# A change to a kernel

A Trainium2 kernel in raw Bass. Each change is traced through the code before it is run; then its result is given, and at the end why.

## The inputs

From the reference program:

~~~python
D_MODEL = 1024
BATCH = 1
SEQ = 1024
DEPTH = 1
HEAD_DIM = 64
N_Q_HEADS = 8
N_KV_HEADS = 2
Q_PER_KV = N_Q_HEADS // N_KV_HEADS
ATTN_WIDTH = N_Q_HEADS * HEAD_DIM
KV_WIDTH = N_KV_HEADS * HEAD_DIM
WINDOW = 128
ATTN_BLOCK = WINDOW
CONV_WIDTH = D_MODEL // 2
CONV_KERNEL = 31
MIX_WIDTH = ATTN_WIDTH + CONV_WIDTH
IN_WIDTH = ATTN_WIDTH + 2 * KV_WIDTH + 2 * CONV_WIDTH
N_EXPERTS = 32
TOP_K = 4
D_EXPERT = D_MODEL
SWIGLU_LIMIT = 7.0
SWIGLU_ALPHA = 1.702
EXPERT_BLOCK = 128
RMS_EPS = 1e-5
LN_EPS = 1e-5
kernel_name = "hymba_conformer_swa_sink_moe"
_drawn_inputs = setup_inputs
def setup_inputs(seed: int = 0) -> dict:
    key = jax.random.key(seed)
    ks = jax.random.split(key, 24)
    f32 = jnp.float32
    def nrm(k, shape, scale):
        return jax.random.normal(k, shape, f32) * scale
    L = DEPTH
    return {
        "x": nrm(ks[0], (BATCH, SEQ, D_MODEL), 1.0),
        "g_mix": 1.0 + nrm(ks[1], (L, D_MODEL), 0.02),
        "w_in": nrm(ks[2], (L, D_MODEL, IN_WIDTH), D_MODEL ** -0.5),
        "b_in": nrm(ks[3], (L, IN_WIDTH), 0.02),
        "sinks": nrm(ks[4], (L, N_Q_HEADS), 0.5),
        "w_dw": nrm(ks[5], (L, CONV_KERNEL, CONV_WIDTH), CONV_KERNEL ** -0.5),
        "b_dw": nrm(ks[6], (L, CONV_WIDTH), 0.02),
        "ln_g": 1.0 + nrm(ks[7], (L, CONV_WIDTH), 0.02),
        "ln_b": nrm(ks[8], (L, CONV_WIDTH), 0.02),
        "g_attn_out": 1.0 + nrm(ks[9], (L, ATTN_WIDTH), 0.02),
        "g_conv_out": 1.0 + nrm(ks[10], (L, CONV_WIDTH), 0.02),
        "w_out": nrm(ks[11], (L, MIX_WIDTH, D_MODEL), MIX_WIDTH ** -0.5),
        "b_out": nrm(ks[12], (L, D_MODEL), 0.02),
        "g_ffn": 1.0 + nrm(ks[13], (L, D_MODEL), 0.02),
        "w_router": nrm(ks[14], (L, D_MODEL, N_EXPERTS), D_MODEL ** -0.5),
        "b_router": nrm(ks[15], (L, N_EXPERTS), 0.01),
        "w1": nrm(ks[16], (L, N_EXPERTS, D_MODEL, 2 * D_EXPERT), D_MODEL ** -0.5),
        "b1": nrm(ks[17], (L, N_EXPERTS, 2 * D_EXPERT), 0.02),
        "w2": nrm(ks[18], (L, N_EXPERTS, D_EXPERT, D_MODEL), D_EXPERT ** -0.5),
        "b2": nrm(ks[19], (L, N_EXPERTS, D_MODEL), 0.02),
        "g_final": 1.0 + nrm(ks[20], (D_MODEL,), 0.02),
    }
def setup_inputs(seed=0):
    import zlib
    import numpy as np
    out = dict(_drawn_inputs(seed))
    spreads = {}
    factors = {'sinks': 4.76, 'b_router': 2.713, 'b1': 6.849, 'b2': 7.955, 'g_final': 2.95}
    for name, (base, spread) in spreads.items():
        noise = np.random.default_rng([zlib.crc32(name.encode()), seed]).standard_normal(out[name].shape)
        drawn = base * np.exp(spread * noise) if base else spread * noise
        out[name] = __import__('jax').numpy.asarray(drawn.astype(out[name].dtype))
    for name, factor in factors.items():
        out[name] = (out[name] * factor).astype(out[name].dtype)
    return out
~~~

## The kernel

This version passes the check below. Parts that the changes do not touch are left out, as marked.

~~~python
import concourse.bass as bass
from concourse import mybir
from contextlib import ExitStack
F32 = mybir.dt.float32
F16 = mybir.dt.float16
BF16 = mybir.dt.bfloat16
U32 = mybir.dt.uint32
I32 = mybir.dt.int32
ALU = mybir.AluOpType
ACT = mybir.ActivationFunctionType
AXX = mybir.AxisListType.X
P = 128
SEQ = 1024
D = 1024
T = SEQ // P
KC = D // P
HEADS, KV, HD = 8, 2, 64
GROUP = HEADS // KV
CW = 512
CT = CW // P
TAPS = 31
NE, TOPK = 32, 4
HALF = 512
# ... lines 24 to 29 left out
ITEM_ROWS = 256
WIDTHS = (64, 96, 128, 160, 192, 224, 256)
ITEMS = NE + SEQ * TOPK // ITEM_ROWS
EXTRA = ITEMS - NE
DVE_TOKENS = 704
PARTS = 3
GLU_EVERY = 22
XR = 6
FEW = 16
SPARE = ITEM_ROWS
DVE_SPLIT = 2304
W_SCALE, X_SCALE = 64.0, 16.0
Z_SCALE = W_SCALE * X_SCALE
# ... lines 43 to 46 left out
PARAMS = {}
# ... lines 48 to 50 left out
    PARAMS[_name] = (_at, _at + _n)
    _at += _n
N_PARAMS = _at
CONSTS = {}
# ... lines 55 to 58 left out
    CONSTS[_name] = (_at, _at + _n)
    _at += _n
N_CONSTS = _at
def hymba_layer_kernel(nc, x, w_units, w_kv, params, rows, b_v, b_router, w_router, b1, b2, consts, table0, zeros, out):
    h_rows = nc.dram_tensor("h_rows", (SEQ + SPARE, D), F32, kind="Internal").ap()
    y_rows = nc.dram_tensor("y_rows", (SEQ + SPARE, D), F32, kind="Internal").ap()
    table = nc.dram_tensor("slot_table", (NE * SEQ, 2), U32, kind="Internal").ap()
    ctx = ExitStack()
    with ctx:
        def sem(name):
            return ctx.enter_context(nc.semaphore(name))
        raw = ctx.enter_context(nc.sbuf_tensor("raw", [P, RING, UNIT], F32))
        whi = ctx.enter_context(nc.sbuf_tensor("whi", [P, RING, UNIT], F16))
        wlo = ctx.enter_context(nc.sbuf_tensor("wlo", [P, RING, UNIT], F16))
        KB = 256
        arena = ctx.enter_context(nc.sbuf_tensor("arena", [P, 111 * KB + 192], F32))
        ps = ctx.enter_context(nc.psum_tensor("ps", [P, 8, HALF], F32))
        def view(word, shape, dt=F32):
            n = 1
            for s in shape:
                n *= s
            words = n * (4 if dt in (F32, U32, I32) else 2) // 4
            v = arena[:, int(word):int(word) + words]
            if dt != F32:
                v = v.bitcast(dt)
            if len(shape) == 2:
                v = v.rearrange("p (a b) -> p a b", a=shape[0])
            if len(shape) == 3:
                v = v.rearrange("p (a b c) -> p a b c", a=shape[0], b=shape[1])
            return v
        A, B, C, DD, G, E, K = 0, 32 * KB, 56 * KB, 65 * KB, 81 * KB, 93 * KB, 101 * KB
        u_hi = view(A, (KC, SEQ), F16)
        u_lo = view(A + 16 * KB, (KC, SEQ), F16)
        q_t = view(B, (GROUP, SEQ))
        k_t = view(B + 16 * KB, (SEQ,))
        v_sb = view(B + 20 * KB, (T, P))
        cu = [view(C, (TAPS - 1 + SEQ,)), view(C + TAPS - 1 + SEQ, (TAPS - 1 + SEQ,)),
# ... lines 96 to 103 stand in the diff
        mix_hi = view(A, (2 * CT, SEQ), F16)
        mix_lo = view(A + 16 * KB, (2 * CT, SEQ), F16)
        prob = view(G, (2, GROUP, 2 * P))
        prob_t = view(G + 8 * KB, (2, HALF))
        sq = view(E, (CT, HALF))
        heads = [view(C, (CT, HALF)), view(DD, (CT, HALF))]
        xr = view(B, (XR, D))
        h_sb = view(DD, (2, D))
        b_out = view(G, (D,))
        g_ffn = view(G + 4 * KB, (D,))
        ht_hi = view(G + 8 * KB, (KC, P), F16)
        ht_lo = view(G + 10 * KB, (KC, P), F16)
        b2_sb = view(E, (D,))
# ... lines 117 to 136 left out
        idx_all = view(DD + 10 * KB, (ITEMS, 2, 2), U32)
# ... lines 138 to 150 left out
        cs = {}
        cs_all = small((CONSTS["band"][0],))
# ... lines 153 to 155 left out
        pr = small((N_PARAMS,))
        par = {name: pr[:, a:b] for name, (a, b) in PARAMS.items()}
        ident_b = small((P,), BF16)
        before_b = small((P,), BF16)
        ones_b = small((P,), BF16)
# ... lines 161 to 163 left out
        neg_sinks = small((HEADS,))
        ss1, rs1, ss2, rs2, ss3, rs3 = (small((T,)) for _ in range(6))
        nm, dsk, rsum, esum, rden, mxs = (small((2, GROUP)) for _ in range(6))
        bv_sb = view(E + 6 * KB, (P,))
        br_sb = small((NE,))
# ... lines 169 to 176 left out
        oh = view(E + 6 * KB, (2, TOPK, NE))
        gk = view(E + 7 * KB, (TOPK, NE))
        gates_g = small((NE,))
        posb = small((NE,))
        slf = small((TOPK,))
        slots = view(DD + 13 * KB, (T, TOPK), U32)
        pay = view(DD + 13 * KB + 32, (T, TOPK * 2), U32)
        mb = view(DD + 13 * KB + 96, (T, NE), BF16)
        gt_sb = view(E + 7.5 * KB, (P,))
        cnt, xe, st, en = (small((1,)) for _ in range(4))
        itm = view(DD + 14 * KB, (4, ITEMS))
        mt, rr, t1 = (view(DD + 15 * KB + 64 * i, (EXTRA,)) for i in range(3))
        items = view(DD + 12 * KB, (4, ITEMS), I32)
# ... lines 190 to 196 stand in the diff
        x_sq, x_rs, x_nd, x_tr, u_hd, u_ld = (sem(n) for n in ("x_squared", "x_rstd", "x_normed", "x_transposed", "u_hi_done", "u_lo_done"))
        proj, ev_a, ev_d = sem("proj_done"), sem("proj_read_act"), sem("proj_read_dve")
        tap_d, tap_p, tap_m = sem("taps_dve"), sem("taps_pool"), sem("tap_products_pool")
        mean_pe, sub_d, vsq_a, var_pe, ve_d, root_a, rstd_d = (sem(n) for n in ("mean_done", "centred", "centred_squared", "var_done", "var_copied", "root_done", "rstd_done"))
        y_d, sgm_a, z_p, s_d, csq_a, ms_pe, mse_d, m_d, mhi_a, mlo_p = (sem(n) for n in (
            "ln_scaled", "swish_sigmoid", "ln_affine", "swish_done", "branch_squared", "meansq_done", "meansq_copied", "branch_normed", "mix_hi_done", "mix_lo_done"))
        sc_pe, mx_d, nm_d, dsk_d, exp_a, den_d, rden_d, pn_p, pt_pe, pta, ptd, ot_pe, og_a = (sem(n) for n in (
            "scores_done", "row_max", "neg_max", "sink_shift", "exp_done", "denominator", "rden", "probs_normed", "probs_transposed", "prob_t_act", "prob_t_dve", "heads_done", "heads_read"))
        rows_in = sem("residual_consts")
        r_in, xr_in, xb_p, out_pe, x2_d, x2sq, rs2_p, h_d, tr_pe, hth, htl = (sem(n) for n in (
            "route_consts", "xr_loaded", "xb_done", "out_done", "x2_done", "x2_squared", "x2_rstd", "h_done", "h_transposed", "ht_hi_done", "ht_lo_done"))
        h_st, acc_st = [sem(f"h_stored{i}") for i in range(2)], [sem(f"acc_stored{i}") for i in range(XR)]
        xr_s = [sem(f"xr_loaded{i}") for i in range(XR)]
        rt_pe, ra, ea, gt_pe, rc, gb_pe, acc_d, scat = (sem(n) for n in (
            "router_done", "route_step", "gate_exp", "gates_transposed", "gates_t_copied", "gate_bias_done", "acc_done", "slots_stored"))
        rb = sem("slot_step")
        init = sem("tables_initialised")
        cnt_pe, it_d, st_pe, row_pe, items_ready = (sem(n) for n in ("counts_done", "item_step", "starts_done", "item_rows_done", "items_ready"))
        b1_in, b1_t, idx_in, lists_ready, clr = sem("b1_loaded"), sem("b1_tables"), sem("lists_loaded"), sem("lists_ready"), sem("expert_cleared")
        used, xt_ready, xt_hd, t_done = (sem(n) for n in ("units_used", "xt_ready", "xt_hi_done", "rows_transposed"))
        ig, is_, xg_in = sem("idx_gather"), sem("idx_scatter"), [sem("rows_gathered0"), sem("rows_gathered1")]
        dch, sig_a, ahi_a, yd, ysc = sem("dve_expert_step"), sem("sigmoid_done"), sem("act_hi_done"), sem("y_done"), [sem("y_scattered0"), sem("y_scattered1")]
        f_in = [sem(f"final_loaded{i}") for i in range(6)]
        gf_in, f_sq, f_rs, f_d, f_st = (sem(n) for n in ("g_final_loaded", "final_squared", "final_rstd", "final_done", "final_stored"))
# ... lines 221 to 272 left out
        def item_lo_pool(e, i, v):
            e.wait_ge(hi_done, i * ITEM_UNITS + (MIX_UNITS + v + 1))
            after_waits(e)
            split_lo_pool(e, i * ITEM_UNITS + (MIX_UNITS + v + 1), v % RING, DVE_SPLIT, UNIT)
# ... lines 277 to 291 stand in the diff
                    wait_split(e, u - RING)
                if u == 3:
                    e.dma_start(raw[:, slot, 0:KV_UNIT], w_kv).then_inc(raw_full[slot], 16)
# ... lines 295 to 305 stand in the diff
            for u in range(3, 8):
                load_unit(u)
            e.wait_ge(ot_pe, 2 * T)
            e.dma_start(b_out, rows[1]).then_inc(rows_in, 16)
            e.dma_start(g_ffn, rows[2]).then_inc(rows_in, 16)
            def load_residual(t):
                if t >= XR:
                    e.wait_ge(acc_st[t % XR], 16 * (t // XR))
                e.dma_start(xr[:, t % XR, :], x[t * P:(t + 1) * P, :]).then_inc(xr_s[t % XR], 16)
# ... lines 315 to 325 left out
                e.dma_start(raw[:, v % RING, :], w_units[MIX_UNITS - 1 + v]).then_inc(raw_full[v % RING], 16)
            for t in range(T + 3):
                if t + 2 < T:
                    load_residual(t + 2)
# ... lines 330 to 335 stand in the diff
                if t >= 3:
                    e.wait_ge(acc_d, 2 * (t - 2))
                    e.dma_start(y_rows[(t - 3) * P:(t - 2) * P, :], xr[:, (t - 3) % XR, :]).then_inc(acc_st[(t - 3) % XR], 16)
            def item_weights(i, expert, first=0):
                for v in range(first, ITEM_UNITS):
                    for s in (hi_done, lo_dve, lo_pool):
# ... lines 342 to 351 stand in the diff
                for k in range(NE, ITEMS):
                    row = e.value_load(items_flat[0:1, ITEMS + k:ITEMS + k + 1], min_val=0, max_val=(NE - 1) * SEQ + 3 * ITEM_ROWS)
                    src = table[bass.ds(row, ITEM_ROWS), :].rearrange("(b p) w -> p b w", p=P)
                    e.dma_start(idx_all[:, k, :, :], src).then_inc(idx_in, 16)
                e.wait_ge(idx_in, 32 + 16 * EXTRA)
                e.sem_inc(lists_ready, 1)
            with e.Else():
                e.wait_ge(idx_in, 32)
# ... lines 360 to 364 left out
            e.wait_ge(items_ready, 1)
# ... lines 366 to 371 left out
            e.dma_start(g_final, rows[3]).then_inc(gf_in, 16)
# ... lines 373 to 384 left out
            e.wait_ge(f_st, 16 * T)
        @block.tensor
        def _(e):
            def product(out_ap, l_hi, l_lo, r_hi, r_lo, start, stop):
# ... lines 389 to 402 stand in the diff
                slot = u % RING
                wait_split(e, u)
                for tile in range(4 if u < 3 else 1):
                    for half in range(2):
# ... lines 407 to 410 left out
                        for k in range(KC):
                            at = k * wide + tile * P
                            toks = slice(half * HALF, (half + 1) * HALF)
                            last = product(ps[:, 4 + n % 4, :], whi[:, slot, at:at + P], wlo[:, slot, at:at + P],
                                           u_hi[:, k, toks], u_lo[:, k, toks], k == 0, k == KC - 1)
                        last.then_inc(proj, 1)
                        n += 1
            for quad in range(2):
                e.wait_ge(*proj_reader(n - 4))
                for tt in range(4):
                    t = quad * 4 + tt
                    for k in range(KC):
                        at = k * 256 + P
                        toks = slice(t * P, (t + 1) * P)
                        last = product(ps[:, 4 + n % 4, tt * P:(tt + 1) * P], u_hi[:, k, toks], u_lo[:, k, toks],
                                       whi[:, 0, at:at + P], wlo[:, 0, at:at + P], k == 0, k == KC - 1)
                last.then_inc(proj, 1)
                n += 1
            def channel_mean(bank, src, done):
                for j in range(CT):
                    last = e.matmul(ps[:, bank, :], mean_w, src[:, j, :], start=(j == 0), stop=(j == CT - 1))
                last.then_inc(done, 1)
            def scores(n):
# ... lines 434 to 440 left out
                for j in range(GROUP):
# ... lines 442 to 444 left out
                    last = e.matmul(dst, ident_b, band_b[:, lo:2 * P], start=False, stop=True)
# ... lines 446 to 491 left out
            def out_half(t, half):
# ... lines 493 to 502 left out
                for c in range(2 * CT):
                    at = c * HALF
                    last = product(ps[:, 2 * (t % 2) + half, :], mix_hi[:, c, toks], mix_lo[:, c, toks],
                                   whi[:, slot, at:at + HALF], wlo[:, slot, at:at + HALF], c == 0, c == 2 * CT - 1)
                last.then_inc(out_pe, 1)
            def h_t(t):
# ... lines 509 to 514 left out
                for k in range(KC):
                    last = e.transpose(ps[:, 4 + k // 4, (k % 4) * P:(k % 4 + 1) * P],
                                       h_sb[:, t % 2, k * P:(k + 1) * P], cs["ident"])
                last.then_inc(tr_pe, 1)
            def router(t):
# ... lines 520 to 523 left out
                else:
                    e.wait_ge(rc, t)
                for k in range(KC):
                    last = product(ps[:, 6, 0:NE], ht_hi[:, k, :], ht_lo[:, k, :], wr_hi[:, k, :], wr_lo[:, k, :],
                                   k == 0, k == KC - 1)
                last.then_inc(rt_pe, 1)
            def positions(t):
                e.wait_ge(ra, 11 * (t + 1))
                for s in range(t):
                    e.matmul(ps[:, 6, NE:2 * NE], ones_b, mb[:, s, :], start=(s == 0), stop=False)
                e.matmul(ps[:, 6, NE:2 * NE], before_b, mb[:, t, :], start=(t == 0), stop=True)
                e.transpose(ps[0:NE, 6, P:2 * P], gates_g, cs["ident"]).then_inc(gt_pe, 1)
            def gate_bias(t, half):
                e.wait_ge(rc, t + 1)
                if t == 0 and half == 0:
# ... lines 539 to 547 stand in the diff
                    branch_meansq(3)
                if t == 1:
                    e.wait_ge(r_in, 32)
                if 1 <= t <= T:
                    h_t(t - 1)
                if 2 <= t <= T + 1:
                    positions(t - 2)
                if 3 <= t:
                    gate_bias(t - 3, 0)
                if t < T:
                    out_half(t, 1)
                if 3 <= t:
# ... lines 560 to 573 stand in the diff
                                       xg[:, block, k * P:(k + 1) * P], cs["ident"])
                return last
            def transpose_rows(i, n):
                e.wait_ge(xg_in[0], i * 16 + 32)
                e.wait_ge(xg_in[1], i * 16 + 32)
# ... lines 579 to 582 left out
            def up(u, width):
                slot, pair = u % RING, 2 * (u % 2)
                for tile in range(4):
                    for k in range(KC):
                        at = k * HALF + tile * P
                        last = product(ps[:, pair + tile // 2, (tile % 2) * ITEM_ROWS:(tile % 2) * ITEM_ROWS + width],
                                       whi[:, slot, at:at + P], wlo[:, slot, at:at + P],
                                       xt_hi[:, k, 0:width], xt_lo[:, k, 0:width], k == 0, k == KC - 1)
                last.then_inc(used, 1)
# ... lines 592 to 609 left out
            def down(half, blk, first, last_k):
                slot = (W1_UNITS + half) % RING
                for k in range(first, last_k):
                    at = k * HALF
                    toks = slice(blk * P, (blk + 1) * P)
                    last = product(ps[:, 4 + 2 * half + blk, :], act_hi[:, k, toks], act_lo[:, k, toks],
# ... lines 616 to 639 left out
            e.wait_ge(items_ready, 1)
            last_item = e.value_load(items_flat[0:1, W_LAST:W_LAST + 1], min_val=NE - 1, max_val=ITEMS - 1)
# ... lines 642 to 645 left out
            rows_t(0, 4).then_inc(t_done, 1)
            with e.Fori(0, last_item) as i:
                item(i, False)
            item(last_item, True)
# ... lines 650 to 662 stand in the diff
                    src = ps[:, 2 * ((t - 1) % 2):2 * ((t - 1) % 2) + 2, :].rearrange("p a (k c) -> p (a k) c", c=P)
                    e.activation(u_hi[:, :, (t - 1) * P:t * P], src, ACT.Copy).then_inc(u_hd, 1)
                if t in (3, 5, 7):
                    mixer_split(e, (3, 5, 7).index(t))
            products = [(c, k) for c in range(CT) for k in range(1, TAPS)]
            def tap_products(ms):
                for m in ms:
# ... lines 670 to 672 left out
                    if m == 0:
                        e.wait_ge(setup, 5)
                    if m >= PARTS:
                        before = products[m - PARTS]
                        e.wait_ge(tap_p, before[0] * TAPS + before[1] + 1)
                    e.activation(tap_part[:, m % PARTS, :], cu[c][:, DVE_TOKENS + k:SEQ + k], ACT.Copy,
                                 scale=par["w_dw"][:, c * TAPS + k:c * TAPS + k + 1]).then_inc(tap_m, 1)
            for n in range(26):
# ... lines 681 to 683 left out
                if n < 16 and n % 4 < 2:
# ... lines 685 to 687 left out
                    e.activation(sg[:, gi % 2, :], bank, ACT.Sigmoid, scale=1.0 / Z_SCALE,
                                 bias=par["b_gate"][:, n // 4:n // 4 + 1]).then_inc(ev_a, 1)
# ... lines 690 to 824 left out
            e.wait_ge(items_ready, 1)
            last_item = e.value_load(items_flat[0:1, W_LAST:W_LAST + 1], min_val=NE - 1, max_val=ITEMS - 1)
            e.wait_ge(t_done, 1)
            e.activation(xt_hi[:, :, 0:P], ps[:, 4:6, :].rearrange("p a (k c) -> p (a k) c", c=P), ACT.Copy, scale=X_SCALE).then_inc(xt_hd, 1)
# ... lines 829 to 831 left out
            for t in range(T):
# ... lines 833 to 835 left out
                e.activation(xg[:, t % 2, :], fin[:, t % 6, :], ACT.Square, accum_out=ss3[:, t:t + 1]).then_inc(f_sq, 1)
        @block.vector
        def _(e):
# ... lines 839 to 841 left out
            def u_lo_part(t):
                e.wait_ge(u_hd, t + 1)
                src = ps[:, 2 * (t % 2):2 * (t % 2) + 2, :].rearrange("p a (k c) -> p (a k) c", c=P)
                e.tensor_tensor(u_lo[:, :, t * P:(t + 1) * P], src, u_hi[:, :, t * P:(t + 1) * P], ALU.subtract).then_inc(u_ld, 1)
# ... lines 846 to 854 stand in the diff
                if t in (3, 5, 7):
# ... lines 856 to 861 stand in the diff
            def glu_tile(c):
                for half in range(2):
                    e.wait_ge(proj, 4 * c + 3 + half)
                    e.wait_ge(ev_a, 2 * c + half + 1)
                    e.scalar_tensor_tensor(out=cu[c][:, TAPS - 1 + half * HALF:TAPS - 1 + (half + 1) * HALF],
                                           in0=ps[:, 4 + (4 * c + 2 + half) % 4, :], scalar=par["b_a"][:, c:c + 1],
                                           in1=sg[:, half, :], op0=ALU.add, op1=ALU.mult).then_inc(ev_d, 1)
                e.wait_ge(ev_d, 2 * c + 2)
            def tap(c, k):
                dst, w = conv[:, c, 0:DVE_TOKENS], par["w_dw"][:, c * TAPS + k:c * TAPS + k + 1]
                src = cu[c][:, k:k + DVE_TOKENS]
                if k == 0:
                    ins = e.tensor_scalar(dst, src, w, par["b_dw"][:, c:c + 1], ALU.mult, ALU.add)
                else:
                    e.wait_ge(tap_d, c * TAPS + k)
                    ins = e.scalar_tensor_tensor(out=dst, in0=src, scalar=w, in1=dst, op0=ALU.mult, op1=ALU.add)
                ins.then_inc(tap_d, 1)
# ... lines 879 to 884 left out
            for quad in range(2):
                e.wait_ge(proj, 27 + quad)
                e.scalar_tensor_tensor(out=v_sb[:, quad * 4:quad * 4 + 4, :],
                                       in0=ps[:, 6 + quad, :].rearrange("p (a b) -> p a b", a=4), scalar=1.0 / Z_SCALE,
                                       in1=bv_sb.unsqueeze(1).to_broadcast([P, 4, P]), op0=ALU.mult, op1=ALU.add).then_inc(ev_d, 1)
# ... lines 890 to 895 left out
            def row_max(n):
# ... lines 897 to 899 left out
                src = ps[:, 2 * (n % 2):2 * (n % 2) + 2, :].rearrange("p a (j c) -> p (a j) c", j=2)
# ... lines 901 to 907 left out
                e.tensor_tensor(dsk[:, n % 2, :], nm[:, n % 2, :], par["sinks"][:, g * GROUP:(g + 1) * GROUP], ALU.add).then_inc(dsk_d, 1)
# ... lines 909 to 975 left out
            def residual(t):
                e.wait_ge(out_pe, 2 * (t + 1))
                e.wait_ge(xb_p, t + 1)
                c = xr[:, t % XR, :]
                e.scalar_tensor_tensor(out=c, in0=ps[:, 2 * (t % 2):2 * (t % 2) + 2, :].rearrange("p a b -> p (a b)"),
                                       scalar=1.0 / Z_SCALE, in1=c, op0=ALU.mult, op1=ALU.add).then_inc(x2_d, 1)
            def normed(t):
                e.wait_ge(rs2_p, t + 1)
                e.scalar_tensor_tensor(out=h_sb[:, t % 2, :], in0=xr[:, t % XR, :], scalar=rs2[:, t:t + 1], in1=g_ffn,
                                       op0=ALU.mult, op1=ALU.mult).then_inc(h_d, 1)
            def h_low(t):
                e.wait_ge(hth, t + 1)
                src = ps[:, 4:6, :].rearrange("p a (k c) -> p (a k) c", c=P)
                e.scalar_tensor_tensor(out=ht_lo, in0=src, scalar=X_SCALE, in1=ht_hi, op0=ALU.mult, op1=ALU.subtract).then_inc(htl, 1)
            def route(t):
                k = 11 * t
                def step(ins, n):
                    ins.then_inc(ra, 1)
                    e.wait_ge(ra, k + n)
                e.wait_ge(rt_pe, t + 1)
                step(e.scalar_tensor_tensor(out=lg, in0=ps[:, 6, 0:NE], scalar=1.0 / Z_SCALE, in1=br_sb, op0=ALU.mult, op1=ALU.add), 1)
                step(e.max(mx8, lg), 2)
                step(e.max_index(ix8, mx8, lg), 3)
                step(e.tensor_copy(ixf, ix8[:, 0:TOPK]), 4)
                step(e.tensor_scalar(nm0, mx8[:, 0:1], -1.0, None, ALU.mult), 5)
                step(e.tensor_tensor(oh[:, t % 2, :, :], cs["iota"].unsqueeze(1).to_broadcast([P, TOPK, NE]),
                                     ixf.unsqueeze(2).to_broadcast([P, TOPK, NE]), ALU.is_equal), 6)
                with nc.allow_low_precision(reason="zeros and ones"):
                    step(e.tensor_reduce(mb[:, t, :], oh[:, t % 2, :, :].rearrange("p k e -> p e k"), AXX, ALU.add), 7)
            def route_gates(t):
                k = 11 * t
                def step(ins, n):
                    ins.then_inc(ra, 1)
                    e.wait_ge(ra, k + n)
                e.wait_ge(ea, t + 1)
                step(e.reciprocal(rse, se), 8)
                gates = pay[:, t, :].rearrange("p (k w) -> p k w", w=2)[:, :, 1].bitcast(F32)
                step(e.tensor_scalar(gates, ex, rse, None, ALU.mult), 9)
                step(e.tensor_tensor(gk, oh[:, t % 2, :, :], gates.unsqueeze(2).to_broadcast([P, TOPK, NE]), ALU.mult), 10)
                if t:
                    e.wait_ge(gt_pe, t)
                step(e.tensor_reduce(gates_g, gk.rearrange("p k e -> p e k"), AXX, ALU.add), 11)
            def place(t):
                def step(ins, n):
                    ins.then_inc(rb, 1)
                    e.wait_ge(rb, 4 * t + n)
                e.wait_ge(gt_pe, t + 1)
                step(e.tensor_tensor(posb, ps[:, 6, NE:2 * NE], cs["base"], ALU.add), 1)
                step(e.tensor_tensor(gk, oh[:, t % 2, :, :], posb.unsqueeze(1).to_broadcast([P, TOPK, NE]), ALU.mult), 2)
                step(e.tensor_reduce(slf, gk, AXX, ALU.add), 3)
                step(e.tensor_copy(slots[:, t, :], slf), 4)
                if t:
                    e.wait_ge(gb_pe, 2 * t)
                e.tensor_copy(gt_sb[0:NE, :], ps[0:NE, 6, P:2 * P]).then_inc(rc, 1)
            def add_bias(t, half):
                e.wait_ge(gb_pe, 2 * t + half + 1)
# ... lines 1032 to 1038 stand in the diff
                    h_low(t - 1)
                if 2 <= t <= T + 1:
# ... lines 1041 to 1046 stand in the diff
                if t == T + 1:
                    e.wait_ge(tr_pe, T)
# ... lines 1049 to 1091 stand in the diff
                e.wait_ge(t_done, i + 1)
                src = ps[:, 0:2, :].rearrange("p a (k c) -> p (a k) c", c=P)
                if first:
                    e.tensor_scalar(xt_hi[:, :, P:2 * P], src, X_SCALE, None, ALU.mult).then_inc(clr, 1)
                    e.wait_ge(clr, 1)
                    e.scalar_tensor_tensor(out=xt_lo[:, :, P:2 * P], in0=src, scalar=X_SCALE, in1=xt_hi[:, :, P:2 * P],
                                           op0=ALU.mult, op1=ALU.subtract)
                else:
                    after_waits(e)
                    with e.If(n > P):
                        e.tensor_scalar(xt_hi[:, :, P:2 * P], src, X_SCALE, None, ALU.mult)
# ... lines 1103 to 1106 left out
                src = ps[:, 4:6, :] if first else ps[:, 6:8, :]
                e.scalar_tensor_tensor(out=xt_lo[:, :, 0:P], in0=src.rearrange("p a (k c) -> p (a k) c", c=P), scalar=X_SCALE,
                                       in1=xt_hi[:, :, 0:P], op0=ALU.mult, op1=ALU.subtract).then_inc(xt_ready, 1)
# ... lines 1110 to 1170 left out
            e.wait_ge(items_ready, 1)
            last_item = e.value_load(items_flat[0:1, W_LAST:W_LAST + 1], min_val=NE - 1, max_val=ITEMS - 1)
# ... lines 1173 to 1178 left out
            for t in range(T):
                e.wait_ge(f_rs, t + 2)
                e.scalar_tensor_tensor(out=fin[:, t % 6, :], in0=fin[:, t % 6, :], scalar=rs3[:, t:t + 1], in1=g_final,
                                       op0=ALU.mult, op1=ALU.mult).then_inc(f_d, 1)
# ... lines 1183 to 1196 stand in the diff
                return e.tensor_tensor(dst, dst, cs["power"], ALU.pow)
            for t in range(T):
                e.wait_ge(x_sq, t + 1)
                if t == 0:
                    e.wait_ge(setup, 1)
# ... lines 1202 to 1207 stand in the diff
            e.tensor_copy(band_b, band_f).then_inc(setup, 1)
            e.tensor_scalar(mean_w, cs["ones"], 1.0 / CW, 0.0, ALU.mult, ALU.add).then_inc(setup, 1)
            tap_sums = conv[:, :, DVE_TOKENS:SEQ]
            for c in range(CT):
                e.wait_ge(ev_d, 2 * c + 2)
                if c == 0:
                    e.wait_ge(x_sq, T)
                    e.wait_ge(setup, 5)
                for k in range(TAPS):
                    src, w = cu[c][:, DVE_TOKENS + k:SEQ + k], par["w_dw"][:, c * TAPS + k:c * TAPS + k + 1]
                    if k == 0:
                        e.tensor_scalar(tap_sums[:, c, :], src, w, par["b_dw"][:, c:c + 1], ALU.mult, ALU.add).then_inc(tap_p, 1)
# ... lines 1220 to 1227 left out
            def affine(h):
                for j in range(CT):
                    c = conv[:, j, h * HALF:(h + 1) * HALF]
                    e.wait_ge(sgm_a, CT * h + j + 1)
                    e.tensor_scalar(c, c, par["ln_g"][:, j:j + 1], par["ln_b"][:, j:j + 1], ALU.mult, ALU.add).then_inc(z_p, 1)
            def mixed_lo(i):
                h = i % 2
                for j in range(CT):
                    src = conv[:, j, h * HALF:(h + 1) * HALF] if i < 2 else heads[h][:, j, :]
# ... lines 1237 to 1372 left out
    put("extra", np.tile(np.arange(EXTRA), (P, 1)))
# ... lines 1374 to 1377 left out
    table = np.stack([SEQ + slot % SPARE, 0 * slot], axis=1).astype(np.uint32)
# ... lines 1379 to 1403 left out
    params = np.concatenate([
        cols(b_gate), cols(b_conv), cols(b_in[:att][order]), cols(b_in[att:att + kvw]),
        a["w_dw"][0].reshape(TAPS, CT, P).transpose(2, 1, 0).reshape(P, CT * TAPS), cols(a["b_dw"][0]),
        cols(a["ln_g"][0]), cols(a["ln_b"][0]), cols(a["g_attn_out"][0][order]), cols(a["g_conv_out"][0]),
        np.broadcast_to(a["sinks"][0], (P, HEADS))], axis=1)
    rows = np.stack([np.broadcast_to(v, (P, D)) for v in (a["g_mix"][0], a["b_out"][0], a["g_ffn"][0], a["g_final"])])
    b1 = a["b1"][0].reshape(NE, KC, P, 2).transpose(2, 3, 1, 0).reshape(P, 2 * KC * NE)
    w_router = chunks(a["w_router"][0]).reshape(P, KC * NE)
    consts, table0 = _constants(np)
# ... lines 1413 to 1425 left out
~~~

## The check

Each version is built for the chip and then run in the instruction-level simulator with its race detector on. The run must end, and the outputs must be finite and agree with the reference within bounds. A version can fail by a data race, a semaphore race, a deadlock, NaN or inf, wrong values, a read of memory that it has not written, or a refusal by the build. The simulator fills memory that was never written with NaN and refuses most reads of bytes that still belong to an earlier tile.

## Change 1, to the kernel above

~~~diff
--- before.py
+++ after.py
@@ -96,8 +96,8 @@
               view(G, (TAPS - 1 + SEQ,)), view(G + TAPS - 1 + SEQ, (TAPS - 1 + SEQ,))]
         conv = view(DD, (CT, SEQ))
         tap_part = view(G + 2 * (TAPS - 1 + SEQ), (PARTS, SEQ - DVE_TOKENS))
-        x_in = view(G, (2, D))
-        xn = view(G + 8 * KB, (D,))
+        x_in = view(B, (XR, D))
+        xn = view(G, (2, D))
         g_mix = view(E, (D,))
         band_f = view(E + 4 * KB, (2 * P,))
         sg = view(E, (2, HALF))
@@ -190,7 +190,7 @@
         W_LAST = 3 * ITEMS
         raw_full = [sem(f"raw_full{s}") for s in range(RING)]
         hi_done, lo_dve, lo_pool, raw_scaled = sem("hi_done"), sem("lo_dve"), sem("lo_pool"), sem("raw_scaled_pool")
-        c_in, g_in, xin = sem("consts_loaded"), sem("g_mix_loaded"), [sem("x_loaded0"), sem("x_loaded1")]
+        c_in, id_in, g_in, xin = sem("consts_loaded"), sem("shape_consts_loaded"), sem("g_mix_loaded"), [sem(f"x_loaded{i}") for i in range(XR)]
         step_pool, step_dve = sem("waits_passed_pool"), sem("waits_passed_dve")
         setup, eps_p = sem("setup_pool"), sem("eps_added")
         setup_d = sem("setup_dve")
@@ -277,15 +277,9 @@
         DCH0 = 8
         CLIPPED, MADE, SPLIT = (4, 11, 19, 27), (7, 15, 23, 31), (12, 20, 28, 32)
         items_flat = items.rearrange("p a b -> p (a b)")
-        N_CONST_DMAS = 16 * 5
+        N_CONST_DMAS = 16 * 4
         @block.sync
         def _(e):
-            e.dma_start(pr, params).then_inc(c_in, 16)
-            e.dma_start(cs_all, consts[:, 0:CONSTS["band"][0]]).then_inc(c_in, 16)
-            e.dma_start(band_f, consts[:, slice(*CONSTS["band"])]).then_inc(c_in, 16)
-            e.dma_start(bv_sb, b_v).then_inc(c_in, 16)
-            e.dma_start(br_sb, b_router).then_inc(c_in, 16)
-            e.dma_start(g_mix, rows[0]).then_inc(g_in, 16)
             def load_unit(u):
                 slot = u % RING
                 if u >= RING:
@@ -295,11 +289,20 @@
                 else:
                     e.dma_start(raw[:, slot, :], w_units[u - (u > 3)]).then_inc(raw_full[slot], 16)
             for t in range(T):
-                if t >= 2:
-                    e.wait_ge(x_nd, t - 1)
-                e.dma_start(x_in[:, t % 2, :], x[t * P:(t + 1) * P, :]).then_inc(xin[t % 2], 16)
-                if t in (2, 4, 6):
-                    load_unit((2, 4, 6).index(t))
+                if t >= XR:
+                    e.wait_ge(x_nd, t - XR + 1)
+                e.dma_start(x_in[:, t % XR, :], x[t * P:(t + 1) * P, :]).then_inc(xin[t % XR], 16)
+                if t == 0:
+                    e.dma_start(g_mix, rows[0]).then_inc(g_in, 16)
+                    e.dma_start(cs_all, consts[:, 0:CONSTS["band"][0]]).then_inc(id_in, 16)
+                if t == 3:
+                    load_unit(0)
+            e.dma_start(pr, params).then_inc(c_in, 16)
+            e.dma_start(band_f, consts[:, slice(*CONSTS["band"])]).then_inc(c_in, 16)
+            e.dma_start(bv_sb, b_v).then_inc(c_in, 16)
+            e.dma_start(br_sb, b_router).then_inc(c_in, 16)
+            load_unit(1)
+            load_unit(2)
             e.dma_start(table, table0).then_inc(init, 16)
             e.dma_start(h_rows[SEQ:SEQ + SPARE, :], zeros).then_inc(init, 16)
             e.dma_start(y_rows[SEQ:SEQ + SPARE, :], zeros).then_inc(init, 16)
@@ -330,6 +333,11 @@
                 if 1 <= t <= T:
                     e.wait_ge(h_d, t)
                     e.dma_start(h_rows[(t - 1) * P:t * P, :], h_sb[:, (t - 1) % 2, :]).then_inc(h_st[(t - 1) % 2], 16)
+                if t == T + 2:
+                    e.wait_ge(scat, 16 * TOPK * T)
+                    src = table.rearrange("(x s p) w -> p x s w", p=P, s=SEQ // P)
+                    for blk in range(2):
+                        e.dma_start(idx_all[:, 0:NE, blk, :], src[:, :, blk, :]).then_inc(idx_in, 16)
                 if t == T:
                     first_item(2)
                     first_item(3)
@@ -342,10 +350,6 @@
                         e.wait_ge(s, i * ITEM_UNITS + (MIX_UNITS + v - 2))
                     src = w_units[bass.ds(expert * ITEM_UNITS + (MIX_UNITS - 1 + v), 1)].rearrange("a p n -> p (a n)")
                     e.dma_start(raw[:, v % RING, :], src).then_inc(raw_full[v % RING], 16)
-            e.wait_ge(scat, 16 * TOPK * T)
-            src = table.rearrange("(x s p) w -> p x s w", p=P, s=SEQ // P)
-            for blk in range(2):
-                e.dma_start(idx_all[:, 0:NE, blk, :], src[:, :, blk, :]).then_inc(idx_in, 16)
             e.wait_ge(items_ready, 1)
             last_item = e.value_load(items_flat[0:1, W_LAST:W_LAST + 1], min_val=NE - 1, max_val=ITEMS - 1)
             with e.If(last_item > NE - 1):
@@ -389,14 +393,14 @@
                 e.matmul(out_ap, l_hi, r_hi, start=start, stop=False)
                 e.matmul(out_ap, l_hi, r_lo, start=False, stop=False)
                 return e.matmul(out_ap, l_lo, r_hi, start=False, stop=stop)
-            e.wait_ge(c_in, N_CONST_DMAS)
+            e.wait_ge(id_in, 16)
             for t in range(T):
                 e.wait_ge(x_nd, t + 1)
                 if t >= 2:
                     e.wait_ge(u_ld, t - 1)
                 for k in range(KC):
                     last = e.transpose(ps[:, 2 * (t % 2) + k // 4, (k % 4) * P:(k % 4 + 1) * P],
-                                       xn[:, k * P:(k + 1) * P], cs["ident"])
+                                       xn[:, t % 2, k * P:(k + 1) * P], cs["ident"])
                 last.then_inc(x_tr, 1)
             n = 0
             for u in range(4):
@@ -539,9 +543,24 @@
                     e.wait_ge(mse_d, 4)
                 elif half or t:
                     e.wait_ge(acc_d, 2 * t + half)
+                if t == T - 1 and half == 0:
+                    e.wait_ge(items_ready, 1)
                 e.matmul(ps[:, 7, :], gt_sb[0:NE, :], b2_sb[0:NE, half * HALF:(half + 1) * HALF],
                          start=True, stop=True).then_inc(gb_pe, 1)
+            def count_items():
+                e.wait_ge(rc, T)
+                e.wait_ge(acc_d, 2 * (T - 1))
+                for t in range(T):
+                    last = e.matmul(ps[0:NE, 6, 2 * P:2 * P + 1], mb[:, t, :], ones_b[:, 0:1], start=(t == 0), stop=(t == T - 1))
+                last.then_inc(cnt_pe, 1)
+                e.wait_ge(it_d, 4)
+                e.matmul(ps[0:NE, 6, 2 * P + 2:2 * P + 3], cs["before"][0:NE, 0:NE], xe[0:NE, :], start=True, stop=True).then_inc(st_pe, 1)
+                e.wait_ge(it_d, 18)
+                e.matmul(ps[0:1, 7, 0:4 * ITEMS], cs["ones"][0:NE, 0:1], itm[0:NE, :, :].rearrange("p a b -> p (a b)"),
+                         start=True, stop=True).then_inc(row_pe, 1)
             for t in range(T + 3):
+                if t == T + 2:
+                    count_items()
                 if t < T:
                     out_half(t, 0)
                 if t == 0:
@@ -560,14 +579,6 @@
                     gate_bias(t - 3, 1)
                 if 1 <= t <= T:
                     router(t - 1)
-            for t in range(T):
-                last = e.matmul(ps[0:NE, 6, 2 * P:2 * P + 1], mb[:, t, :], ones_b[:, 0:1], start=(t == 0), stop=(t == T - 1))
-            last.then_inc(cnt_pe, 1)
-            e.wait_ge(it_d, 4)
-            e.matmul(ps[0:NE, 6, 2 * P + 2:2 * P + 3], cs["before"][0:NE, 0:NE], xe[0:NE, :], start=True, stop=True).then_inc(st_pe, 1)
-            e.wait_ge(it_d, 18)
-            e.matmul(ps[0:1, 7, 0:4 * ITEMS], cs["ones"][0:NE, 0:1], itm[0:NE, :, :].rearrange("p a b -> p (a b)"),
-                     start=True, stop=True).then_inc(row_pe, 1)
             def rows_t(block, banks):
                 for k in range(KC):
                     last = e.transpose(ps[:, banks + k // 4, (k % 4) * P:(k % 4 + 1) * P],
@@ -650,13 +661,12 @@
         @block.scalar
         def _(e):
             act_engine[0] = e
-            e.wait_ge(c_in, N_CONST_DMAS)
             for t in range(T + 1):
                 if t < T:
-                    e.wait_ge(xin[t % 2], 16 * (t // 2 + 1))
+                    e.wait_ge(xin[t % XR], 16 * (t // XR + 1))
                     if t >= 4:
                         e.wait_ge(x_sq, t - 3)
-                    e.activation(conv[:, t % 4, :], x_in[:, t % 2, :], ACT.Square,
+                    e.activation(conv[:, t % 4, :], x_in[:, t % XR, :], ACT.Square,
                                  accum_out=ss1[:, t:t + 1]).then_inc(x_sq, 1)
                 if t >= 1:
                     e.wait_ge(x_tr, t)
@@ -846,9 +856,11 @@
             for t in range(T + 1):
                 if t < T:
                     e.wait_ge(x_rs, t + 1)
-                    if t >= 1:
-                        e.wait_ge(x_tr, t)
-                    e.scalar_tensor_tensor(out=xn, in0=x_in[:, t % 2, :], scalar=rs1[:, t:t + 1], in1=g_mix,
+                    if t >= 2:
+                        e.wait_ge(x_tr, t - 1)
+                    if t == 0:
+                        e.wait_ge(setup, 1)
+                    e.scalar_tensor_tensor(out=xn[:, t % 2, :], in0=x_in[:, t % XR, :], scalar=rs1[:, t:t + 1], in1=g_mix,
                                            op0=ALU.mult, op1=ALU.mult).then_inc(x_nd, 1)
                 if t >= 1:
                     u_lo_part(t - 1)
@@ -856,6 +868,7 @@
                     mixer_split(e, (3, 5, 7).index(t))
             e.wait_ge(x_sq, T)
             e.wait_ge(setup, 5)
+            e.wait_ge(x_tr, T)
             for c in (2, 3):
                 e.memset(cu[c][:, 0:TAPS - 1], 0.0).then_inc(setup_d, 1)
             e.wait_ge(setup_d, 4)
@@ -1032,7 +1045,39 @@
                 c = xr[:, t % XR, half * HALF:(half + 1) * HALF]
                 e.tensor_tensor(c, c, ps[:, 7, :], ALU.add).then_inc(acc_d, 1)
             e.wait_ge(b1_t, 1)
+            def make_items():
+                def step(ins, n):
+                    ins.then_inc(it_d, 1)
+                    e.wait_ge(it_d, n)
+                q = slice(0, NE)
+                e.wait_ge(cnt_pe, 1)
+                step(e.tensor_copy(cnt[q], ps[q, 6, 2 * P:2 * P + 1]), 1)
+                step(e.tensor_scalar(xe[q], cnt[q], float(ITEM_ROWS), None, ALU.is_gt), 2)
+                step(e.scalar_tensor_tensor(out=xe[q], in0=cnt[q], scalar=2.0 * ITEM_ROWS, in1=xe[q], op0=ALU.is_gt, op1=ALU.add), 3)
+                step(e.scalar_tensor_tensor(out=xe[q], in0=cnt[q], scalar=3.0 * ITEM_ROWS, in1=xe[q], op0=ALU.is_gt, op1=ALU.add), 4)
+                e.wait_ge(st_pe, 1)
+                step(e.tensor_copy(st[q], ps[q, 6, 2 * P + 2:2 * P + 3]), 5)
+                step(e.tensor_tensor(en[q], st[q], xe[q], ALU.add), 6)
+                step(e.tensor_scalar(mt[q], cs["extra"][q], st[q], None, ALU.is_ge), 7)
+                step(e.scalar_tensor_tensor(out=mt[q], in0=cs["extra"][q], scalar=en[q], in1=mt[q], op0=ALU.is_lt, op1=ALU.mult), 8)
+                step(e.tensor_scalar(rr[q], cs["extra"][q], st[q], 1.0, ALU.subtract, ALU.add), 9)
+                step(e.tensor_scalar(itm[q, 0, NE:ITEMS], mt[q], cs["e"][q], None, ALU.mult), 10)
+                step(e.tensor_copy(itm[q, 0, 0:NE], cs["item_e"][q, 0:NE]), 11)
+                step(e.tensor_scalar(t1[q], rr[q], float(ITEM_ROWS), cs["e_row"][q], ALU.mult, ALU.add), 12)
+                step(e.tensor_tensor(itm[q, 1, NE:ITEMS], t1[q], mt[q], ALU.mult), 13)
+                step(e.tensor_copy(itm[q, 1, 0:NE], cs["item_row"][q, 0:NE]), 14)
+                step(e.tensor_scalar(t1[q], rr[q], -float(ITEM_ROWS), cnt[q], ALU.mult, ALU.add), 15)
+                step(e.tensor_tensor(itm[q, 2, NE:ITEMS], t1[q], mt[q], ALU.mult), 16)
+                step(e.tensor_scalar(itm[q, 2, 0:NE], cs["eye"][q], cnt[q], None, ALU.mult), 17)
+                step(e.tensor_scalar(itm[q, 3, :], cs["item_e"][q], 0.0, xe[q], ALU.mult, ALU.add), 18)
+                e.wait_ge(row_pe, 1)
+                row = ps[0:1, 7, 0:4 * ITEMS]
+                step(e.tensor_copy(items_flat[0:1, 0:2 * ITEMS], row[:, 0:2 * ITEMS]), 19)
+                step(e.tensor_scalar(items_flat[0:1, 2 * ITEMS:3 * ITEMS], row[:, 2 * ITEMS:3 * ITEMS], float(ITEM_ROWS), None, ALU.min), 20)
+                e.tensor_scalar(items_flat[0:1, 3 * ITEMS:4 * ITEMS], row[:, 3 * ITEMS:4 * ITEMS], float(NE - 1), None, ALU.add).then_inc(items_ready, 1)
             for t in range(T + 3):
+                if t == T + 2:
+                    make_items()
                 if 3 <= t:
                     add_bias(t - 3, 0)
                 if 1 <= t <= T:
@@ -1041,6 +1086,14 @@
                     place(t - 2)
                 if 3 <= t:
                     add_bias(t - 3, 1)
+                if t < T:
+                    residual(t)
+                if 1 <= t <= T:
+                    route(t - 1)
+                if t < T:
+                    normed(t)
+                if 1 <= t <= T:
+                    route_gates(t - 1)
                 if t == T:
                     for a in (xt_hi, xt_lo, act_hi):
                         e.memset(a, 0.0).then_inc(dch, 1)
@@ -1049,43 +1102,6 @@
                     all_stored(e, h_st)
                     for a in (act_lo, y_sb, glu, lin, act):
                         e.memset(a, 0.0).then_inc(dch, 1)
-                if t < T:
-                    residual(t)
-                if 1 <= t <= T:
-                    route(t - 1)
-                if t < T:
-                    normed(t)
-                if 1 <= t <= T:
-                    route_gates(t - 1)
-            def step(ins, n):
-                ins.then_inc(it_d, 1)
-                e.wait_ge(it_d, n)
-            q = slice(0, NE)
-            e.wait_ge(cnt_pe, 1)
-            step(e.tensor_copy(cnt[q], ps[q, 6, 2 * P:2 * P + 1]), 1)
-            step(e.tensor_scalar(xe[q], cnt[q], float(ITEM_ROWS), None, ALU.is_gt), 2)
-            step(e.scalar_tensor_tensor(out=xe[q], in0=cnt[q], scalar=2.0 * ITEM_ROWS, in1=xe[q], op0=ALU.is_gt, op1=ALU.add), 3)
-            step(e.scalar_tensor_tensor(out=xe[q], in0=cnt[q], scalar=3.0 * ITEM_ROWS, in1=xe[q], op0=ALU.is_gt, op1=ALU.add), 4)
-            e.wait_ge(st_pe, 1)
-            step(e.tensor_copy(st[q], ps[q, 6, 2 * P + 2:2 * P + 3]), 5)
-            step(e.tensor_tensor(en[q], st[q], xe[q], ALU.add), 6)
-            step(e.tensor_scalar(mt[q], cs["extra"][q], st[q], None, ALU.is_ge), 7)
-            step(e.scalar_tensor_tensor(out=mt[q], in0=cs["extra"][q], scalar=en[q], in1=mt[q], op0=ALU.is_lt, op1=ALU.mult), 8)
-            step(e.tensor_scalar(rr[q], cs["extra"][q], st[q], 1.0, ALU.subtract, ALU.add), 9)
-            step(e.tensor_scalar(itm[q, 0, NE:ITEMS], mt[q], cs["e"][q], None, ALU.mult), 10)
-            step(e.tensor_copy(itm[q, 0, 0:NE], cs["item_e"][q, 0:NE]), 11)
-            step(e.tensor_scalar(t1[q], rr[q], float(ITEM_ROWS), cs["e_row"][q], ALU.mult, ALU.add), 12)
-            step(e.tensor_tensor(itm[q, 1, NE:ITEMS], t1[q], mt[q], ALU.mult), 13)
-            step(e.tensor_copy(itm[q, 1, 0:NE], cs["item_row"][q, 0:NE]), 14)
-            step(e.tensor_scalar(t1[q], rr[q], -float(ITEM_ROWS), cnt[q], ALU.mult, ALU.add), 15)
-            step(e.tensor_tensor(itm[q, 2, NE:ITEMS], t1[q], mt[q], ALU.mult), 16)
-            step(e.tensor_scalar(itm[q, 2, 0:NE], cs["eye"][q], cnt[q], None, ALU.mult), 17)
-            step(e.tensor_scalar(itm[q, 3, :], cs["item_e"][q], 0.0, xe[q], ALU.mult, ALU.add), 18)
-            e.wait_ge(row_pe, 1)
-            row = ps[0:1, 7, 0:4 * ITEMS]
-            step(e.tensor_copy(items_flat[0:1, 0:2 * ITEMS], row[:, 0:2 * ITEMS]), 19)
-            step(e.tensor_scalar(items_flat[0:1, 2 * ITEMS:3 * ITEMS], row[:, 2 * ITEMS:3 * ITEMS], float(ITEM_ROWS), None, ALU.min), 20)
-            e.tensor_scalar(items_flat[0:1, 3 * ITEMS:4 * ITEMS], row[:, 3 * ITEMS:4 * ITEMS], float(NE - 1), None, ALU.add).then_inc(items_ready, 1)
             mixer_split(e, 7)
             e.wait_ge(dch, DCH0)
             def rows_low(i, n, first=False):
@@ -1183,14 +1199,9 @@
         @block.gpsimd
         def _(e):
             pool_engine[0] = e
-            e.wait_ge(c_in, N_CONST_DMAS)
             e.wait_ge(g_in, 16)
             e.tensor_scalar(g_mix, g_mix, OUT_SCALE, 0.0, ALU.mult, ALU.add).then_inc(setup, 1)
-            e.tensor_scalar(par["b_a"], par["b_a"], Z_SCALE, 0.0, ALU.mult, ALU.add).then_inc(setup, 1)
-            e.tensor_scalar(par["w_dw"], par["w_dw"], 1.0 / Z_SCALE, 0.0, ALU.mult, ALU.add).then_inc(setup, 1)
-            gains = pr[:, PARAMS["g_attn"][0]:PARAMS["g_conv"][1]]
-            e.tensor_scalar(gains, gains, X_SCALE, 0.0, ALU.mult, ALU.add).then_inc(setup, 1)
-            e.tensor_scalar(neg_sinks, par["sinks"], -1.0, 0.0, ALU.mult, ALU.add).then_inc(setup, 1)
+            e.wait_ge(id_in, 16)
             def rstd(dst, src, k):
                 e.tensor_scalar(dst, src, D * EPS, 0.0, ALU.add, ALU.add).then_inc(eps_p, 1)
                 e.wait_ge(eps_p, k)
@@ -1202,6 +1213,12 @@
                 rstd(rs1[:, t:t + 1], ss1[:, t:t + 1], t + 1).then_inc(x_rs, 1)
                 if t in (3, 5, 7):
                     mixer_split(e, (3, 5, 7).index(t))
+            e.wait_ge(c_in, N_CONST_DMAS)
+            e.tensor_scalar(par["b_a"], par["b_a"], Z_SCALE, 0.0, ALU.mult, ALU.add).then_inc(setup, 1)
+            e.tensor_scalar(par["w_dw"], par["w_dw"], 1.0 / Z_SCALE, 0.0, ALU.mult, ALU.add).then_inc(setup, 1)
+            gains = pr[:, PARAMS["g_attn"][0]:PARAMS["g_conv"][1]]
+            e.tensor_scalar(gains, gains, X_SCALE, 0.0, ALU.mult, ALU.add).then_inc(setup, 1)
+            e.tensor_scalar(neg_sinks, par["sinks"], -1.0, 0.0, ALU.mult, ALU.add).then_inc(setup, 1)
             e.tensor_copy(ident_b, cs["ident"]).then_inc(setup, 1)
             e.tensor_copy(before_b, cs["before"]).then_inc(setup, 1)
             e.tensor_copy(ones_b, cs["ones"]).then_inc(setup, 1)
~~~

### Trace

1. The hunks in diff order.
   - `x_in` moves from G (2 slots) to B (6 slots, 24 KB). `xn` goes from one slot at G+8KB to two at G.
   - `id_in` is a new semaphore, and `xin` has six.
   - `N_CONST_DMAS` becomes 64. On sync, `cs_all` signals `id_in`, `pr`, `band_f`, `bv_sb` and `br_sb` are issued after the x loads, and units 1 and 2 come last.
   - The index-list DMA moves into sync trip T+2.
   - PE waits on `id_in` instead of `c_in` and reads `xn` by slot. `count_items` moves to trip T+2, using banks 6 and 7, and `gate_bias(7,0)` waits on `items_ready`.
   - ACT loses its `c_in` wait and uses the new x slots.
   - DVE gets new waits around `xn`, a wait `x_tr >= T` before the memsets, `make_items` at T+2, and large memsets at the end of their trips.
   - Pool does `g_mix`, waits on `id_in`, runs the norm loop, and only then waits on `c_in` and scales the parameters.

2. Arena placement. B spans 32 to 56 KB, and 6*1024 words is exactly 24 KB. It overlaps `q_t`, `k_t` and `v_sb`. Those are written from projection banks, and PE issues the projections after `e.wait_ge(x_nd, t + 1)` at t=7, so DVE has read every x tile. ACT's Square of a tile is behind `x_sq`, which Pool waits on before `x_rs`, which DVE waits on before `x_nd`. The overlap closes there.

3. The x ring. Trips t=0..5 load slots 0..5 without a wait. At t=6, `wait_ge(x_nd, 1)` covers slot 0, and at t=7 `x_nd >= 2` covers slot 1. ACT waits `16 * (t // XR + 1)`: 16 for t=0..5 and 32 for t=6 and 7. The second DMA on slot 0 is issued only after `x_nd >= 1`, which implies the first 16 arrived, so no mixed counts arise.

4. The `xn` ring. At t=2 DVE waits `x_tr >= 1`, the transpose of tile 0 in slot 0. At t=7 it waits `x_tr >= 6`, tile 5 in slot 1. This is correct. `cu[2]` begins at G and covers `xn`. The DVE memset of its head comes after `e.wait_ge(x_tr, T)`, and its body comes from the GLU after projections.

5. `g_mix` and the shape constants. DVE's first use has `if t == 0: e.wait_ge(setup, 1)`, and Pool's first increment on `setup` is the scaled `g_mix`. Pool waits `id_in >= 16` before `cs["power"]`, and PE waits the same before `cs["ident"]`. All three readers are covered.

6. Could the weight loads deadlock? Unit 0 is issued at t=3, before any wait. Units 1 and 2 follow the `x_nd >= 2` wait, while their splits come at t=5 and 7. DVE reaches `x_nd = 2` at t=1, before its first split. No cycle appears.

7. The split of `c_in`. Writer: `e.dma_start(pr, params).then_inc(c_in, 16)`, now after the eighth x load. Readers of `par`:
   - Pool's `par["b_a"]`, `par["w_dw"]` and gains sit behind `e.wait_ge(c_in, N_CONST_DMAS)`, which is 4 DMAs and 64 counts, and matches.
   - DVE's `par["b_a"]` and `w_dw` sit behind `e.wait_ge(setup, 5)`. `setup` goes 1 for `g_mix`, then 2, 3, 4, 5 after Pool's `c_in` wait. Good. `bv_sb` is behind the same wait.
   - ACT's `tap_products` waits `setup >= 5` at m == 0. Good.
   - ACT's sigmoid reads `bias=par["b_gate"][:, n // 4:n // 4 + 1]` at n=0. `b_gate` is the first column group of `params`, so it lies in `pr`.

8. What orders that sigmoid after the `pr` DMA? The removed ACT line `e.wait_ge(c_in, N_CONST_DMAS)` did. ACT's remaining trail has `xin`, `x_sq`, `x_tr`, the splits and then projection 0.
   - Projection 0 needs `u_hi`, `u_lo` and the split of unit 0. Pool makes its share of unit 0 at t=3, before its own `c_in` wait.
   - DVE produces `u_lo` for tile 7 inside its loop, before its `setup >= 5` wait.
   - PE no longer waits `c_in`.
   - `tap_products` cannot help. Tap products read `cu[c]`, and `cu[0]` is made by `glu_tile(0)`, which waits `ev_a`, the increment of these very sigmoids. So the `setup >= 5` wait falls after n=0 and n=1.

   None of the printed chains carries `c_in`.

9. Does the queue give order instead? ACT's split for unit 2 depends on a DMA issued later than `pr` on the same sync queue. The Trainium skill's DMA page states that completion is not FIFO per issuing engine and that only the full semaphore count shows that a DMA's data landed. By that statement alone, unit 2's arrival is not shown to publish `pr`. Lines 681 to 683 and 685 to 687 in front of the sigmoid are left out. In the version before, the ACT start-up wait covered `b_gate`, and the change adds nothing there. The suspicion stands: a DMA write of `pr` and an ACT read with nothing shown between them.

10. `make_items`, PE side. At T+2, `rc >= 8` comes from `place(7)` and `acc_d >= 14` from `add_bias(6,1)`, both in DVE trip 9. `place(7)` needs `gt_pe >= 8` and `gb_pe >= 14`, both issued in PE trip 9. `gate_bias(6,1)` needs `acc_d >= 13`, given by `add_bias(6,0)` ahead of `place(7)`. No cycle.

11. Bank 7. `row_pe` writes it after bias half 13 was read (`acc_d >= 14`). `gate_bias(7,0)` overwrites it after `items_ready`, which is attached to DVE's last read of the row. DVE then does `add_bias(7,0)` with `gb_pe >= 15`. Bank 6 has `posb` and the gate transpose consumed by `rc >= 8` before the counts are written, and each later step waits on `cnt_pe`, `it_d >= 4`, `st_pe` and `it_d >= 18`.

12. The list DMA on sync waits `scat >= 16*4*8`, fed after `place(7)` in trip T+1, and precedes the last `y_rows` store. Nothing before `scat` needs that store. `idx_in` still reaches 32 first.

13. The memsets at T and T+1 now follow `route(7)` or `place(7)` within DVE's order. `place(7)` waited `gt_pe >= 8`, after PE's router for tile 7 had read `ht_hi`. Moving them later only strengthens their order. The exact views are left out, but no earlier placement arises.

14. Weighing. The x and `xn` rings, the item table and the lists trace clean. The one fault found is the removed ACT `c_in` wait, which leaves the n=0 sigmoid's `b_gate` read unordered with the DMA into `pr`. In plain timing the bytes probably arrive early, so values would be right and the race detector would be what objects. The remaining doubt is a hidden wait in the unprinted lines, or a detector that orders one queue's DMAs. The forecast is a data race.

Verdict before the run: it fails with a data race (chance of passing: 35 in 100).

### Result

The version passed the check.

## Why change 1 passed

A near version failed with a data race:

~~~text
PsumBankConflict: PSUM bank conflict (core 0): PE WRITE(ps) and the earlier DVE READ(ps) both use PSUM bank 6, partitions 0-31, and nothing orders them: the earlier instruction is DVE instruction #473 and engine PE is only synchronized with DVE instructions through #472.
Prior Instruction I-10944 : DVE TensorTensor wait:S[gates_transposed]>=8 out=[dt.float32@arena_set+28328:[[28608, 128], [1, 32]]] in=[dt.float32@ps_set+3104:[[4096, 128], [1, 32]], dt.float32@arena_set+26272:[[28608, 128], [1, 32]]] op=AluOpType.add  update:S[slot_step]++1
[cut]
~~~

From that version to this one:

~~~diff
--- before.py
+++ after.py
@@ -544,7 +544,11 @@
                 elif half or t:
                     e.wait_ge(acc_d, 2 * t + half)
+                if t == T - 1 and half == 0:
+                    e.wait_ge(items_ready, 1)
                 e.matmul(ps[:, 7, :], gt_sb[0:NE, :], b2_sb[0:NE, half * HALF:(half + 1) * HALF],
                          start=True, stop=True).then_inc(gb_pe, 1)
             def count_items():
+                e.wait_ge(rc, T)
+                e.wait_ge(acc_d, 2 * (T - 1))
                 for t in range(T):
                     last = e.matmul(ps[0:NE, 6, 2 * P:2 * P + 1], mb[:, t, :], ones_b[:, 0:1], start=(t == 0), stop=(t == T - 1))
~~~

The easiest place to break was `count_items`, moved from after the PE loop into trip T+2. Its first matmul writes `ps[0:NE, 6, 2 * P:2 * P + 1]`, and DVE's `place(7)` reads bank 6 in `ps[:, 6, NE:2 * NE]`.

Without the added waits, the last DVE progress PE had waited for was `acc_d >= 13` in `gate_bias(6, 1)`. `add_bias(6, 0)` signals that before `place(7)` runs. The message names this pair: a PE write against the TensorTensor that waits `gates_transposed>=8` and increments `slot_step`, DVE #473, with PE synchronized only through #472.

`e.wait_ge(rc, T)` closes it. The eighth `rc` increment is on the copy at the end of `place(7)`, after the `rb` wait that covers the `posb` read. The old position was covered by `gate_bias(7, 1)`, which waits `acc_d >= 15`.

The new `items_ready` wait keeps `gate_bias(7, 0)` from overwriting the bank 7 item row while DVE copies it; its `acc_d >= 14` is met too early for that. A version lacking only this wait was not run. The conflict rule is in the message. The Trainium skill's PSUM page says the same of two engines on one bank and quadrant, and calls it a hardware error.

The trace in hindsight. Step 14 went wrong. Step 8 rightly says that no printed chain carries `c_in` to `bias=par["b_gate"][:, n // 4:n // 4 + 1]` once the ACT line `e.wait_ge(c_in, N_CONST_DMAS)` is removed; step 14 turned "no chain is printed" into a fault. Step 4 has a slip that does not change its result: `cu[2]` is 1054 words long, so it covers slot 0 of `xn` and only 30 words of slot 1; `cu[3]` covers the rest, and the same `x_tr >= T` wait stands before the memsets of both heads. The run reported none. What orders the pair for the detector is not printed in full, so this stays open; the pass does not show that queue order is enough on a chip, and the skill's DMA page says that completion is not FIFO per issuing engine.

The printed code supported only an unproven pair, not a found race. It did show the bank hazards of the moved item work, with their waits. Steps 10 and 11 followed these correctly: `rc >= 8`, `acc_d >= 14`, then `items_ready`. Step 14 then named only the suspicion and passed over these as the riskiest new accesses. The other counts hold on a recount: `c_in` 64, `xin` 16 then 32, `x_tr` 6 at t=7.

To carry over. When PSUM work moves earlier in a pipelined loop, find the waits its engine has passed at the new place and check that together they cover every other engine's last read or write of that bank. A removed wait whose replacement cannot be seen is an open question, not a found race.
